# A change to a kernel

A Trainium2 kernel in raw Bass. Each change is traced through the code before it is run; then its result is given, and at the end why.

## The inputs

From the reference program:

~~~python
D_MODEL = 1024
BATCH = 1
SEQ = 1024
DEPTH = 2
N_MIXERS = 2
ROPE_THETA = 500000.0
NORM_EPS = 1e-6
Q_BLOCK = 128
MLA_HEADS = 16
MLA_Q_LORA = 384
MLA_KV_LORA = 256
MLA_NOPE = 64
MLA_ROPE = 32
MLA_V = 64
MLA_QK = MLA_NOPE + MLA_ROPE
MLA_DOWN = MLA_Q_LORA + MLA_KV_LORA + MLA_ROPE
DIFF_HEADS = 8
DIFF_HEAD_DIM = 64
DIFF_V = 2 * DIFF_HEAD_DIM
DIFF_ROPE = DIFF_HEAD_DIM // 4
DIFF_QK_WIDTH = DIFF_HEADS * 2 * DIFF_HEAD_DIM
DIFF_V_WIDTH = DIFF_HEADS * DIFF_V
DIFF_QKV = 2 * DIFF_QK_WIDTH + DIFF_V_WIDTH
D_FF = 2816
CONV_WIDTH = 3
N_MLA_LAYERS = (DEPTH + N_MIXERS - 1) // N_MIXERS
N_DIFF_LAYERS = DEPTH // N_MIXERS
kernel_name = 'hybrid_mla_diffattn_convffn_encoder'
_drawn_inputs = setup_inputs
def setup_inputs(seed: int = 0) -> dict:
    key = jax.random.key(seed)
    ks = jax.random.split(key, 24)
    f32 = jnp.float32
    def dense(k, lead, fan_in, fan_out):
        return jax.random.normal(k, lead + (fan_in, fan_out), f32) * fan_in ** -0.5
    def gain(k, shape):
        return 1.0 + 0.02 * jax.random.normal(k, shape, f32)
    na, nb = (N_MLA_LAYERS,), (N_DIFF_LAYERS,)
    return {
        'x': jax.random.normal(ks[0], (BATCH, SEQ, D_MODEL), f32),
        'positions': jnp.broadcast_to(jnp.arange(SEQ, dtype=jnp.int32), (BATCH, SEQ)),
        'attn_norm_g': gain(ks[1], (DEPTH, D_MODEL)),
        'ffn_norm_g': gain(ks[2], (DEPTH, D_MODEL)),
        'final_norm_g': gain(ks[3], (D_MODEL,)),
        'mla_w_down': dense(ks[4], na, D_MODEL, MLA_DOWN),
        'mla_q_norm_g': gain(ks[5], na + (MLA_Q_LORA,)),
        'mla_kv_norm_g': gain(ks[6], na + (MLA_KV_LORA,)),
        'mla_w_uq': dense(ks[7], na, MLA_Q_LORA, MLA_HEADS * MLA_QK),
        'mla_w_ukv': dense(ks[8], na, MLA_KV_LORA, MLA_HEADS * (MLA_NOPE + MLA_V)),
        'mla_w_o': dense(ks[9], na, MLA_HEADS * MLA_V, D_MODEL),
        'diff_w_qkv': dense(ks[10], nb, D_MODEL, DIFF_QKV),
        'diff_lam_q1': 0.1 * jax.random.normal(ks[11], nb + (DIFF_HEAD_DIM,), f32),
        'diff_lam_k1': 0.1 * jax.random.normal(ks[12], nb + (DIFF_HEAD_DIM,), f32),
        'diff_lam_q2': 0.1 * jax.random.normal(ks[13], nb + (DIFF_HEAD_DIM,), f32),
        'diff_lam_k2': 0.1 * jax.random.normal(ks[14], nb + (DIFF_HEAD_DIM,), f32),
        'diff_w_o': dense(ks[15], nb, DIFF_V_WIDTH, D_MODEL),
        'ffn_w_up': dense(ks[16], (DEPTH,), D_MODEL, 2 * D_FF),
        'ffn_conv_w': jax.random.normal(ks[17], (DEPTH, CONV_WIDTH, 2 * D_FF), f32) * CONV_WIDTH ** -0.5,
        'ffn_conv_b': 0.02 * jax.random.normal(ks[18], (DEPTH, 2 * D_FF), f32),
        'ffn_w_down': dense(ks[19], (DEPTH,), D_FF, D_MODEL),
    }
def setup_inputs(seed=0):
    import zlib
    import numpy as np
    out = dict(_drawn_inputs(seed))
    spreads = {}
    factors = {'final_norm_g': 26.928,
     'mla_q_norm_g': 8.0,
     'mla_kv_norm_g': 8.0,
     'diff_lam_k2': 146.992,
     'ffn_norm_g': 8.0,
     'diff_lam_q1': 14.074,
     'diff_lam_k1': 38.126,
     'diff_lam_q2': 25.392,
     'ffn_conv_b': 8.0,
     'diff_w_qkv': 3.197,
     'diff_w_o': 3.214}
    for name, (base, spread) in spreads.items():
        noise = np.random.default_rng([zlib.crc32(name.encode()), seed]).standard_normal(out[name].shape)
        drawn = base * np.exp(spread * noise) if base else spread * noise
        out[name] = __import__('jax').numpy.asarray(drawn.astype(out[name].dtype))
    for name, factor in factors.items():
        out[name] = (out[name] * factor).astype(out[name].dtype)
    return out
~~~

## The kernel

This version passes the check below. Parts that the changes do not touch are left out, as marked.

~~~python
import math
from contextlib import ExitStack
import numpy as np
import concourse.bass as bass
from concourse import mybir
F32 = mybir.dt.float32
F32R = mybir.dt.float32r
I32 = mybir.dt.int32
ACT = mybir.ActivationFunctionType
ALU = mybir.AluOpType
AX_X = mybir.AxisListType.X
P = 128
D_MODEL = 1024
SEQ = 1024
HALF = 512
KT = D_MODEL // P
QT = SEQ // P
NORM_EPS = 1e-6
ROPE_THETA = 500000.0
MLA_HEADS, MLA_NOPE, MLA_ROPE, MLA_V = 16, 64, 32, 64
MLA_QK = MLA_NOPE + MLA_ROPE
MLA_Q_LORA, MLA_KV_LORA = 384, 256
CQ, CKV = MLA_Q_LORA // P, MLA_KV_LORA // P
MLA_UNITS = CQ + CKV + 1
MLA_SCALE = MLA_QK ** -0.5
DIFF_HEADS, DIFF_DIM = 8, 64
# ... lines 27 to 39 left out
V_COLS = V_CONV_B + 2 * 2 * FT
KB = 1024
HX_AT = 28928
# ... lines 43 to 48 left out
PARTS_AT = LOCAL_LO_AT + 6 * KB
CONV_AT = PARTS_AT + 6 * KB
# ... lines 51 to 54 left out
LATENT_FACTOR_AT = LATENT_AT + 20 * KB
# ... lines 56 to 61 left out
C_COLS = C_ROPE + 4
# ... lines 63 to 71 left out
def need(eng, sem, count):
    if isinstance(count, int) and count <= 0:
        return
    eng.wait_ge(sem, count)
def flat(ap):
    return ap.rearrange("p a n -> p (a n)")
def by_half(buf, first=0):
    return lambda k, half: buf[:, first + k, half * HALF:(half + 1) * HALF]
class Norm:
    def __init__(self, sem, tag, n, width, stat, per_tile=False):
        self.n, self.width, self.stat, self.per_tile = n, width, stat, per_tile
        self.steps = [(k, h) for k in range(n) for h in range(2)] if per_tile else \
# ... lines 84 to 90 left out
    def sum_in(self, x, sq, acc, psum_sum, x_ready=None, sq_total=None):
        self.x, self.sq, self.acc, self.psum_sum, self.x_ready = x, sq, acc, psum_sum, x_ready
        self.sq_total = self.n if sq_total is None else sq_total
    def scale_in(self, x, gain, hi, lo, scaled, psum_rstd, x_ready=None):
        self.x, self.gain, self.hi, self.lo = x, gain, hi, lo
# ... lines 96 to 117 left out
def norm_act(act, nm, between=None):
    for i, (k, half) in enumerate(nm.steps):
# ... lines 120 to 142 left out
    cols = slice(half * HALF, (half + 1) * HALF)
# ... lines 144 to 146 left out
    last = k - len(nm.scaled)
# ... lines 148 to 155 left out
    for k, half in nm.steps:
# ... lines 157 to 162 left out
def norm_pool(pool, nm, between=None):
    for i, (k, half) in enumerate(nm.steps):
# ... lines 165 to 168 left out
def norm_sum(pe, nm, ones, added=None):
    pe.wait_ge(nm.sq_added, nm.n if added is None else added)
    for t in range(QT):
        mm = pe.matmul(nm.psum_sum[:, t:t + 1], nm.acc[:, t * P:(t + 1) * P], ones[:, 0:1],
                       start=(t == 0), stop=(t == QT - 1), skip_group_check=True)
    mm.then_inc(nm.sq_summed, 1)
def norm_sum_halves(pe, nm, ones, others, left):
    last = nm.sq[(nm.n - 1) % len(nm.sq)]
    parts = ((nm.acc, 1, nm.sq_added, others), (nm.acc, 0, nm.sq_added, left), (last, 1, nm.sq_ready, None))
    for i, (squares, half, ready, count) in enumerate(parts):
# ... lines 179 to 197 left out
        self.nm, self.x, self.hh, self.hl, self.gain = nm, x, hh, hl, gain
# ... lines 199 to 202 left out
        self.total = space[:, 0, :]
# ... lines 204 to 230 left out
    def __init__(self, sem, tag, space, used=None, count=lambda n: n, total=0):
        self.raw, self.hi, self.lo = space
        self.total = total
        self.loaded, self.hi_done, self.lo_done = sem(tag + "_loaded"), sem(tag + "_hi_done"), sem(tag + "_lo_done")
        self.used, self.count = used or sem(tag + "_used"), count
def weight_space(sb, tag, tiles=KT):
    return [sb(tag + part, [P, tiles, P], dt) for part, dt in (("_raw", F32), ("_hi", F32R), ("_lo", F32R))]
class Ahead:
    def __init__(self, slots, sources):
        self.slots, self.sources = slots, sources
    def load(self, sp, old):
        for w, last, source in zip(self.slots, old, self.sources):
            if last:
                sp.wait_ge(last.hi_done, last.total)
                sp.wait_ge(last.lo_done, last.total)
            sp.dma_start(w.raw[:], source).then_inc(w.loaded, 16)
    def split_high(self, act, old):
        act.wait_ge(old[0].used, old[0].count(old[0].total))
        for w in self.slots:
            split_high(act, w, 0)
    def split_low(self, pool):
        for w in self.slots:
            split_low(pool, w, 0)
# ... lines 254 to 257 left out
def split_high(act, w, n, used=None):
    act.wait_ge(w.loaded, 16 * (n + 1))
    if not (isinstance(n, int) and n == 0):
        act.wait_ge(w.used, w.count(n) if used is None else used)
    act.activation(w.hi[:], w.raw[:], ACT.Copy).then_inc(w.hi_done, 1)
def split_low(pool, w, n):
    pool.wait_ge(w.hi_done, n + 1)
    pool.tensor_tensor(w.lo[:], w.raw[:], w.hi[:].bitcast(F32), ALU.subtract).then_inc(w.lo_done, 1)
def wait_weight(pe, w, n):
    pe.wait_ge(w.hi_done, n + 1)
    pe.wait_ge(w.lo_done, n + 1)
def three_passes(pe, out, w_hi, w_lo, x_hi, x_lo, start, stop):
    pe.matmul(out, w_hi, x_hi, start=start, stop=False)
    pe.matmul(out, w_hi, x_lo, start=False, stop=False)
    return pe.matmul(out, w_lo, x_hi, start=False, stop=stop)
# ... lines 273 to 277 left out
        self.steps = 0
# ... lines 279 to 301 left out
def rope_pool(pool, r, latent_table, diff_tables):
    for value, table in ((1.0, latent_table[:]), (1.0, diff_tables[0]), (0.0, diff_tables[1])):
        pool.memset(table, value).then_inc(r.filled, 1)
def rope_sines(act, r, cst, tables, which):
    sign = cst[:, C_ROPE + 3:C_ROPE + 4]
    for i in which:
        table, to, rows = tables[i]
        act.activation(table[to, :], r.ang[rows, :], ACT.Sin, scale=sign[rows, :]).then_inc(r.table_done, 1)
def rope_tables(latent_table, diff_tables):
    parts = [(latent_table, slice(64, P), slice(64, P))]
# ... lines 312 to 319 stand in the diff
        def sem(name):
            return nc.alloc_semaphore(name=tag + name)
        o_raw = sb("o_raw", [P, KT, SEQ], F32) if outputs is None else outputs
        x_loaded, x_spilled = sem("x_loaded"), sem("x_spilled")
        o_loaded = [sem(f"o_loaded{k}") for k in range(KT)] if outputs is None else None
# ... lines 325 to 331 stand in the diff
        third = [nc.alloc_sbuf_tensor_at(tag + "third" + part, [P, KT, P], dt, offset=at) for part, dt, at in
                 (("_raw", F32, third_at[0]), ("_hi", F32R, third_at[1]), ("_lo", F32R, third_at[1] + 4 * KB))]
        slots = slots + [WeightSlot(sem, "third", third)]
        left_ready = sem("left_ready")
        total = c.enter_context(nc.psum_tensor(tag + "total", [P, SEQ], F32))
# ... lines 337 to 342 stand in the diff
            rstd = c.enter_context(nc.psum_tensor(tag + "rstd", [P, SEQ], F32))
            nm.scale_in(lambda k: o_raw[:, k, :], lambda k: 1.0 - LAM_INIT,
                        by_half(hh), by_half(hl), [q[:] for q in scaled],
                        [rstd[:], total[:]], x_ready=lambda e, k: e.wait_ge(o_loaded[k], 16))
        block = c.enter_context(nc.Block())
        @block.sync
        def _(sp):
            if outputs is None:
                for k in range(KT):
                    sp.dma_start(o_raw[:, k, :], attn_dram[k]).then_inc(o_loaded[k], 16)
# ... lines 353 to 366 left out
        def _(act):
# ... lines 368 to 377 stand in the diff
                act.activation(sq[m % 2][:], out_norm.x(m), ACT.Square).then_inc(out_norm.sq_ready, 1)
            def split(m):
                split_high(act, slots[m % 3], m // 3)
# ... lines 381 to 396 left out
        def _(pool):
# ... lines 398 to 402 left out
            ahead.split_low(pool)
        @block.vector
        def _(dve):
# ... lines 406 to 417 stand in the diff
                dve.tensor_tensor(x[:, m, :], x[:, m, :], acc[m % 2][:], ALU.add).then_inc(out_added, 1)
            def add_last(half):
# ... lines 420 to 422 left out
                else:
                    dve.wait_ge(slots[(KT - 1) % 3].used, (KT - 1) // 3 + 1)
                xm = x[:, KT - 1, cols]
                dve.tensor_tensor(xm, xm, acc[1][:, cols], ALU.add).then_inc(out_added, 1)
# ... lines 427 to 444 left out
        def _(pe):
            ident = cst[:, C_IDENT:C_IDENT + P]
            if normed:
# ... lines 448 to 464 stand in the diff
                        column(s, half, k)
                for k, half in steps[-2:]:
                    parts_ready(k, half)
                for s in range(2):
                    for k, half in steps[-2:]:
                        mm = column(s, half, k)
                    mm.then_inc(slots[s].used, 1)
# ... lines 472 to 486 left out
        self.hi_done, self.lo_done, self.total, self.used, self.count = hi_done, lo_done, total, used, count
# ... lines 488 to 510 left out
        def sem(name):
            return nc.alloc_semaphore(name=f"up{layer}_{name}")
# ... lines 513 to 517 left out
        value = [at("value_hi", [P, KT, P], F32R, PARTS_AT), at("value_lo", [P, KT, P], F32R, CONV_AT + 4 * KB)]
        first, second = slice(0, 4), slice(4, 8)
        self.hi, self.lo = [{"A11": spaces[0][i][:, first, :], "A12": spaces[0][i][:, second, :],
                             "S3": spaces[1][i][:, first, :], "A22": spaces[1][i][:, second, :],
                             "S1": local[:, 0], "S2": local[:, 1], "S4": local[:, 2]}
                            for i, local in ((1, local_hi), (2, local_lo))]
# ... lines 524 to 527 left out
        first, second = slice(0, 4), slice(4, 8)
        gate, value = self.raw[par]
# ... lines 530 to 548 left out
class UpAhead:
    def __init__(self, blocks, up_dram):
        self.blocks, self.up_dram = blocks, up_dram
    def load(self, sp, old):
        for s in range(2):
            sp.wait_ge(old[s].hi_done, old[s].total)
            sp.wait_ge(old[s].lo_done, old[s].total)
            sp.dma_start(self.blocks.raw[0][s], self.up_dram[s]).then_inc(self.blocks.plain[s].loaded, 16)
        for s in range(2):
            sp.dma_start(self.blocks.raw[1][s], self.up_dram[2 + s]).then_inc(self.blocks.raw_loaded[1], 16)
    def split_high(self, act, old):
        split_high(act, self.blocks.plain[1], 0)
        act.wait_ge(self.blocks.summed, 3)
        for name in ("S4", "S2", "S1"):
            block_high(act, self.blocks, 1, 1, name)
        act.wait_ge(old[0].used, old[0].count(old[0].total))
        split_high(act, self.blocks.plain[0], 0)
    def split_low(self, pool):
        add_sums(pool, self.blocks, 1, 1, 32)
        split_low(pool, self.blocks.plain[1], 0)
        for name in ("S4", "S2", "S1"):
            block_low(pool, self.blocks, 1, 1, name)
        split_low(pool, self.blocks.plain[0], 0)
def ffn_phase(nc, layer, x, x_out, x_dram, y_dram, up_dram, down_dram, vecs, cst, ones, nm, out_norm, unscaled, blocks, spaces,
              ahead):
    tag = f"ffn{layer}_"
    with ExitStack() as c:
        def at(name, shape, dt, offset):
            return nc.alloc_sbuf_tensor_at(tag + name, shape, dt, offset=offset)
        def sem(name):
            return nc.alloc_semaphore(name=tag + name)
# ... lines 580 to 586 left out
        ps = c.enter_context(nc.psum_tensor(tag + "ps", [P, 8 * HALF], F32))
# ... lines 588 to 590 left out
        BANK_D, BANK_F, BANK_B, BANK_E = range(4, 8)
# ... lines 592 to 594 left out
        value = ps[:, BANK_D * HALF:(BANK_F + 1) * HALF]
# ... lines 596 to 1090 left out
        def sem(name):
            return nc.alloc_semaphore(name=tag + name)
# ... lines 1093 to 1099 left out
        slots = slots + [WeightSlot(sem, "third", third)]
# ... lines 1101 to 1105 left out
        total, spare = psum("total", HALF), psum("spare", HALF)
        rstd = psum("rstd", SEQ)
        total_cols = total[:, 0:QT]
        nm = Norm(sem, "mn", KT, D_MODEL, stat[0])
# ... lines 1110 to 1119 left out
        nm.psum_rstd = [rstd[:]]
# ... lines 1121 to 1310 left out
class ValueWeights:
    def __init__(self, nc, source):
        def sem(name):
            return nc.alloc_semaphore(name="values_" + name)
        self.source = source
        self.hi = nc.alloc_sbuf_tensor_at("values_hi", [P, CKV, MLA_HEADS * MLA_V], F32R, offset=VALUE_HI_AT)
        self.raw = nc.alloc_sbuf_tensor_at("values_raw", [P, CKV, MLA_HEADS * MLA_V], F32, offset=VALUE_LO_AT)
        self.lo = nc.alloc_sbuf_tensor_at("values_lo", [P, CKV, MLA_HEADS * MLA_V], F32R, offset=VALUE_LO_AT)
# ... lines 1319 to 1321 left out
    def split_high(self, act):
        act.wait_ge(self.loaded, 16)
        act.activation(self.hi[:], self.raw[:], ACT.Copy).then_inc(self.hi_done, 1)
# ... lines 1325 to 1331 stand in the diff
    Q_PARTS = ({0: (0, 0, 2), 2: (0, 2, 3), 4: (1, 0, 2), 6: (1, 2, 3)}, {0: (0, 0, 3), 2: (1, 0, 3)})
    Q_SLOTS = ((2, 6), (0, 2))
    V_SLOTS, K_SLOTS, ODD_KEY_SLOT, Q_SPLIT, K_SPLIT = (0, 4), (4, 6), 1, 3, 5
    VALUE_UNITS = 2 * QT
    with ExitStack() as c:
        def sb(name, shape, dt):
            return c.enter_context(nc.sbuf_tensor(tag + name, shape, dt))
        def sem(name):
            return nc.alloc_semaphore(name=tag + name)
        def psum(name, cols):
            return c.enter_context(nc.psum_tensor(tag + name, [P, cols], F32))
# ... lines 1343 to 1348 left out
        pt_hi = [sb(f"pt_hi{i}", [P, QT, 2 * P], F32R) for i in range(2)]
        pt_lo = [sb(f"pt_lo{i}", [P, QT, 2 * P], F32R) for i in range(2)]
# ... lines 1351 to 1357 left out
        o_ps, proj_ps = psum("o", HALF), psum("proj", HALF)
        scores_ready, max_ready, shift_ready, exp_done, inv_ready, probs_scaled = [
            sem(n) for n in ("scores_ready", "max_ready", "shift_ready", "exp_done", "inv_ready",
                             "probs_scaled")]
        turned, pt_hi_done, pt_lo_done, o_ready, o_part_done, o_added = [
            sem(n) for n in ("turned", "pt_hi_done", "pt_lo_done", "o_ready", "o_part_done",
                             "o_added")]
        proj_taken, proj_act, q_hi_done, q_lo_done, v_zero, passed_on = [
            sem(n) for n in ("proj_taken", "proj_act", "q_hi_done", "q_lo_done", "v_zero",
                             "passed_on")]
        v_hi_done, v_lo_done, odd_key_hi, odd_key_lo = [
            sem(n) for n in ("v_hi_done", "v_lo_done", "odd_key_hi", "odd_key_lo")]
        key_turned, key_summed, key_hi, key_lo = [
# ... lines 1371 to 1376 stand in the diff
            return 3 * h + (2 + half)
        def head_values(h, parity):
            return outputs[:, bass.ds((h - parity) // 2, 1), :].rearrange("p a (k m) -> p (a k) m", m=P) \
# ... lines 1380 to 1407 left out
        def _(act):
# ... lines 1409 to 1427 left out
            def turn_back(n, t, pair):
# ... lines 1429 to 1431 left out
                for half in range(2):
                    act.wait_ge(turned, 2 * n + (half + 1))
                    act.activation(pt[:, 4 * half:4 * half + 4, (t % 2) * P:(t % 2 + 1) * P],
                                   turn_ps[half][:].rearrange("p (k m) -> p k m", m=P),
                                   ACT.Copy).then_inc(pt_hi_done, 1)
            def take_o(p):
                act.wait_ge(o_ready, p + 1)
                act.activation(o_part[0:64, :], o_ps[64:P, 0:2 * P], ACT.Copy).then_inc(o_part_done, 1)
            def head(h, parity, first, last):
# ... lines 1441 to 1456 stand in the diff
                if scores and parity == 0 and t == ODD_KEY_SLOT:
                    take_odd_key(h)
                if scores and parity == 0 and t in V_SLOTS:
                    b = V_SLOTS.index(t)
                    take_v(h + b, b)
                if scores and more and parity == 1 and t in K_SLOTS:
# ... lines 1463 to 1470 stand in the diff
                if t == Q_SPLIT:
                    split_high(act, wq[parity], (h - parity) // 2 + 1, use_q(h, parity, 1) + 1)
                elif parity == 0:
                    split_high(act, wk, h // 2 + 1, use_k(h, 1) + 1)
            def values_out(j):
                act.wait_ge(values_ready, j + 1)
                act.activation(*value_tiles(j), ACT.Copy).then_inc(values_act, 1)
# ... lines 1478 to 1500 left out
        def _(pool):
# ... lines 1502 to 1506 left out
            def head(h, parity, first, last):
                for t in range(HT):
# ... lines 1509 to 1517 left out
                    if not last and t in Q_SLOTS[parity]:
                        low_q(h + 1, 1 - parity, Q_SLOTS[parity].index(t))
                    if parity == 0 and t == ODD_KEY_SLOT:
                        low_odd_key(h)
# ... lines 1522 to 1527 stand in the diff
                        if t == K_SPLIT and parity == 0:
                            split_low(pool, wk, h // 2 + 1)
            def low_odd_key(h):
# ... lines 1531 to 1536 stand in the diff
                                   v[parity][:, :, MLA_V:2 * MLA_V].bitcast(F32), ALU.subtract).then_inc(v_lo_done, 1)
            norm_low(pool, nkv, 0, 1, nkv.lo_even)
            low_q(0, 0, 0)
            for b in range(2):
# ... lines 1541 to 1547 stand in the diff
                dve.wait_ge(proj_ready, use_q(h, parity, half) + 1)
                need(dve, q_lo_done, 2 * h + half)
# ... lines 1550 to 1557 left out
            def add_output(h, parity, t):
                p = 4 * h + (t - LAG_V) // 2
                rows = 64 * (parity if t >= LAG_V else 1 - parity)
                q0 = ((t - LAG_V) // 2) % 4 * 2 * P
                tile = pair_of(h, parity) - (t < LAG_V and parity == 0)
                dve.wait_ge(o_part_done, p + 1)
                out = flat(outputs[:, bass.ds(tile, 1), q0:q0 + 2 * P])
                dve.tensor_tensor(out[rows:rows + 64, :], o_ps[0:64, 0:2 * P],
                                  o_part[0:64, :], ALU.add).then_inc(o_added, 1)
            def slot(h, parity, t, n, first, scores, more):
# ... lines 1568 to 1574 left out
                                      ALU.mult).then_inc(shift_ready, 1)
                if not (first and t == 0) and (scores or t == 0):
# ... lines 1577 to 1582 stand in the diff
                    for half in range(2):
                        dve.wait_ge(pt_hi_done, 2 * m + (half + 1))
# ... lines 1585 to 1591 stand in the diff
                    dve.wait_ge(v_lo_done, h + 2)
                    add_output(h, parity, LAG_V)
# ... lines 1594 to 1631 left out
        def _(pe):
            def project(w, content, base, total, half, free, first=0, end=None):
# ... lines 1634 to 1641 left out
                if end == total:
                    mm.then_inc(proj_ready, 1)
            def give_q(h, parity, half, first=0, end=CQ):
# ... lines 1645 to 1650 stand in the diff
                    if t == 0:
                        if parity == 0:
# ... lines 1653 to 1661 left out
                    for half in range(2):
                        cols = slice(half * HALF, (half + 1) * HALF)
                        mm = three_passes(pe, s_ps[t % 2][:, cols], q_hi[parity][:, q0:q0 + P],
# ... lines 1665 to 1670 stand in the diff
                    if first and t == LAG_T:
                        pe.wait_ge(values_act, QT)
                        pe.wait_ge(values_dve, QT)
                    for half in range(2):
                        need(pe, pt_lo_done, 2 * m + (half - 1))
                        for k in range(4):
                            key = (4 * half + k) * P
# ... lines 1678 to 1699 stand in the diff
                    give_k(h + 1, K_SLOTS.index(t))
            def head(h, parity, first, last):
                for t in range(HT):
                    slot(h, parity, t, HT * h + t, first, True, not last)
            def value_unit(j):
                key = (j // 2) * P
                cols = slice(HALF * (j % 2), HALF * (j % 2) + HALF)
                if j == 0:
                    pe.wait_ge(value.hi_done, 1)
# ... lines 1709 to 1742 left out
                value_unit(j)
            pairs(pe, head)
# ... lines 1745 to 1751 stand in the diff
    proj_ready = sem("mat_proj_ready")
    wq = [WeightSlot(sem, f"mat_wq{b}", [part[:, first:first + CQ, :] for part in weight_spaces[0]], proj_ready,
                     lambda n: 6 * n, total=MLA_HEADS // 2) for b, first in ((0, 0), (1, CQ + CKV))]
    wk = WeightSlot(sem, "mat_wk", [part[:, CQ:CQ + CKV, :] for part in weight_spaces[0]], proj_ready)
    value = ValueWeights(nc, value_dram)
    with ExitStack() as c:
        def sb(name, shape, dt):
            return c.enter_context(nc.sbuf_tensor(name, shape, dt))
# ... lines 1760 to 1766 stand in the diff
            factor = nc.alloc_sbuf_tensor_at("mdn_factor", [P, SEQ], F32, offset=LATENT_FACTOR_AT)
# ... lines 1768 to 1774 stand in the diff
    LAG_V = 5
    HT = QT
    with ExitStack() as c:
        def sb(name, shape, dt):
            return c.enter_context(nc.sbuf_tensor(tag + name, shape, dt))
        def sem(name):
            return nc.alloc_semaphore(name=tag + name)
        def psum(name, cols):
            return c.enter_context(nc.psum_tensor(tag + name, [P, cols], F32))
        pt = sb("pt", [P, 4, QT, 2 * P], F32R)
        pt_hi, pt_lo = [pt[:, i] for i in (0, 1)], [pt[:, i] for i in (2, 3)]
        wkv, wq = slots
# ... lines 1787 to 1793 left out
        factor = sb("factor", [P, SEQ], F32)
# ... lines 1795 to 1805 left out
        s_ps = [psum(f"s{i}", SEQ) for i in range(2)]
        turn_ps = [psum(f"turn{i}", HALF) for i in range(2)]
        o_ps, proj_ps = psum("o", HALF), psum("proj", HALF)
        (scores_ready, max_ready, exp_done, inv_ready, ratio_ready, eps_ready, mixed) = [
            sem(n) for n in ("scores_ready", "max_ready", "exp_done", "inv_ready", "ratio_ready",
                             "eps_ready", "mixed")]
        (turned, pt_hi_done, pt_lo_done, o_ready, o_taken, o_stored, x_stored) = [
            sem(n) for n in ("turned", "pt_hi_done", "pt_lo_done", "o_ready", "o_taken", "o_stored",
                             "x_stored")]
# ... lines 1815 to 1822 left out
        nm.acc, nm.psum_sum, nm.psum_rstd = unscaled.total, s_ps[1][:, 0:QT], [s_ps[1][:]]
# ... lines 1824 to 2261 left out
            def values(h, parity, t):
                p, b = 4 * h + (t - LAG_V) // 2, ((t - LAG_V) // 2) % 2
                pe.wait_ge(pt_lo_done, 4 * p + 4)
                if t == LAG_V:
                    need(pe, sums_taken, h)
                    pe.wait_ge(proj_taken, bank(h, TURN1) + 1)
                need(pe, o_taken, p)
                for k in range(QT):
                    tile = v_tile(k, parity if t >= LAG_V else 1 - parity)
                    mm = three_passes(pe, o_ps[:, 0:2 * P], v_hi[:, tile, :], v_lo[:, tile, :],
                                      pt_hi[b][:, k, :], pt_lo[b][:, k, :], k == 0, k == QT - 1)
                mm.then_inc(o_ready, 1)
# ... lines 2274 to 2390 left out
def encoder_trunk(nc, x, pos, vecs_in, consts_in, mla_down, mla_q, mla_keys, mla_values, mla_o, up0, down0, diff_qkv,
# ... lines 2392 to 2396 left out
    with ExitStack() as c:
        def sb(name, shape, dt):
            return c.enter_context(nc.sbuf_tensor(name, shape, dt))
        vecs, cst, ones = sb("vecs", [P, V_COLS], F32), sb("cst", [P, C_COLS], F32), sb("ones", [P, 1], F32)
        spaces = [weight_space(sb, f"weights{i}") for i in range(2)]
        def slots(tag, totals, used=None, counts=(lambda n: n, lambda n: n)):
            return [WeightSlot(lambda n: nc.alloc_semaphore(name=n), f"{tag}_w{i}", spaces[i], used, counts[i],
# ... lines 2404 to 2414 stand in the diff
        ffn0_norm, diff_norm, ffn1_norm, final_norm = [
# ... lines 2416 to 2418 left out
        up_blocks = [UpBlocks(nc, layer, spaces) for layer in range(2)]
# ... lines 2420 to 2422 left out
        hh, hl = sb("hh", [P, KT, SEQ], F32R), sb("hl", [P, KT, SEQ], F32R)
        def x_in(layer):
            return nc.alloc_sbuf_tensor_at(f"x_in{layer}", [P, KT, SEQ], F32, offset=X_IN_AT)
# ... lines 2426 to 2432 stand in the diff
                                lambda k: vecs[:, V_ATTN_G + KT * DIFF_LAYER + k:V_ATTN_G + KT * DIFF_LAYER + k + 1])
# ... lines 2434 to 2464 left out
    values = ukv[:, :, MLA_NOPE:].reshape(CKV, P, MLA_HEADS * MLA_V).transpose(1, 0, 2)
# ... lines 2466 to 2501 left out
    down, q_heads, key_pairs, values = pack_mla(w["mla_w_down"][0], w["mla_w_uq"][0], w["mla_w_ukv"][0])
# ... lines 2503 to 2523 left out
~~~

## The check

Each version is built for the chip and then run in the instruction-level simulator with its race detector on. The run must end, and the outputs must be finite and agree with the reference within bounds. A version can fail by a data race, a semaphore race, a deadlock, NaN or inf, wrong values, a read of memory that it has not written, or a refusal by the build. The simulator fills memory that was never written with NaN and refuses most reads of bytes that still belong to an earlier tile.

## Change 1, to the kernel above

~~~diff
--- before.py
+++ after.py
@@ -312,8 +312,9 @@
     for rows, table in ((slice(0, 32), diff_tables[0]), (slice(32, 64), diff_tables[1])):
         parts += [(table, slice(q, q + 32), rows) for q in (0, 64)]
     return parts
+EARLY_SPLITS, EARLY_PRODUCTS = 5, 2
 def project_phase(nc, tag, x, hh, hl, w_dram, cst, ones, attn_dram, outputs, x_dram, spill_dram, nm, out_norm, slots,
-                  ahead):
+                  ahead, acc=None, early=None):
     with ExitStack() as c:
         def sb(name, shape, dt):
             return c.enter_context(nc.sbuf_tensor(tag + name, shape, dt))
@@ -325,7 +326,8 @@
         o_hi, o_lo = sem("o_hi"), sem("o_lo")
         out_added = sem("out_added")
         warm = nc.alloc_sbuf_tensor_at(tag + "warm", [P, 1], F32, offset=WARM_AT if outputs is None else THIRD_RAW_AT - 4 * KB)
-        acc = [c.enter_context(nc.psum_tensor(f"{tag}acc{s}", [P, SEQ], F32)) for s in range(2)]
+        if acc is None:
+            acc = [c.enter_context(nc.psum_tensor(f"{tag}acc{s}", [P, SEQ], F32)) for s in range(2)]
         sq = [sb(f"sq{i}", [P, SEQ], F32) for i in range(2)]
         sq_acc = sb("sq_acc", [P, SEQ], F32)
         third_at = (THIRD_RAW_AT, THIRD_HI_AT) if outputs is None else (THIRD_RAW_AT, X_OUT_AT + 20 * KB)
@@ -337,6 +339,7 @@
         out_norm.sum_in(lambda k: flat(x[:, bass.ds(k, 1), :]), [q[:] for q in sq], sq_acc[:], total[:, 0:QT],
                         sq_total=KT + 1)
         normed = nm is not None
+        own_splits = [(k, half) for half in range(2) for k in range(KT)][EARLY_SPLITS:]
         if normed:
             scaled = [nc.alloc_sbuf_tensor_at(f"{tag}scaled{i}", [P, SEQ], F32, offset=RAW_AT + 4 * SEQ * i)
                       for i in range(3)]
@@ -368,10 +371,9 @@
             if normed:
                 norm_act(act, nm)
             else:
-                for k in range(KT):
-                    act.activation(hh[:, k, 0:HALF], o_raw[:, k, 0:HALF], ACT.Copy).then_inc(o_hi, 1)
-                for k in range(KT):
-                    act.activation(hh[:, k, HALF:SEQ], o_raw[:, k, HALF:SEQ], ACT.Copy).then_inc(o_hi, 1)
+                for k, half in own_splits:
+                    cols = slice(half * HALF, (half + 1) * HALF)
+                    act.activation(hh[:, k, cols], o_raw[:, k, cols], ACT.Copy).then_inc(o_hi, 1)
             act.activation(warm[:], ones[:, 0:1], ACT.Sqrt)
             def square(m):
                 act.wait_ge(out_added, m + 1)
@@ -406,12 +408,11 @@
             if normed:
                 norm_dve(dve, nm)
             else:
-                for half in range(2):
-                    for k in range(KT):
-                        cols = slice(half * HALF, (half + 1) * HALF)
-                        dve.wait_ge(o_hi, KT * half + k + 1)
-                        dve.tensor_tensor(hl[:, k, cols], o_raw[:, k, cols], hh[:, k, cols].bitcast(F32),
-                                          ALU.subtract).then_inc(o_lo, 1)
+                for i, (k, half) in enumerate(own_splits):
+                    cols = slice(half * HALF, (half + 1) * HALF)
+                    dve.wait_ge(o_hi, i + 1)
+                    dve.tensor_tensor(hl[:, k, cols], o_raw[:, k, cols], hh[:, k, cols].bitcast(F32),
+                                      ALU.subtract).then_inc(o_lo, 1)
             dve.wait_ge(x_loaded, 16)
             def add(m):
                 dve.wait_ge(slots[m % 3].used, m // 3 + 1)
@@ -448,17 +449,18 @@
                 norm_spread(pe, nm, ident)
             def column(m, half, k):
                 w, cols = slots[m % 3], slice(half * HALF, (half + 1) * HALF)
-                return three_passes(pe, acc[m % 2][:, cols], w.hi[:, k, :], w.lo[:, k, :], hh[:, k, cols], hl[:, k, cols],
+                high, low = early if early and half == 0 and k < EARLY_SPLITS else (hh, hl)
+                return three_passes(pe, acc[m % 2][:, cols], w.hi[:, k, :], w.lo[:, k, :], high[:, k, cols], low[:, k, cols],
                                     k == 0, k == KT - 1)
             def first_units():
                 for s in range(2):
                     wait_weight(pe, slots[s], 0)
-                steps = nm.steps if normed else [(k, half) for half in range(2) for k in range(KT)]
+                steps = nm.steps if normed else [(k, half) for half in range(2) for k in range(KT)][EARLY_PRODUCTS:]
                 def parts_ready(k, half):
                     if normed:
                         norm_wait(pe, nm, k, half)
-                    else:
-                        pe.wait_ge(o_lo, KT * half + k + 1)
+                    elif (k, half) in own_splits:
+                        pe.wait_ge(o_lo, own_splits.index((k, half)) + 1)
                 for k, half in steps[:-2]:
                     parts_ready(k, half)
                     for s in range(2):
@@ -1325,7 +1327,7 @@
     def split_low(self, pool):
         pool.wait_ge(self.hi_done, 1)
         pool.tensor_tensor(self.lo[:], self.raw[:], self.hi[:].bitcast(F32), ALU.subtract).then_inc(self.lo_done, 1)
-def mla_attention_phase(nc, lat, table, q_dram, key_dram, cst, outputs, s_ps, factor, nkv, value, wq, wk, proj_ready, ahead):
+def mla_attention_phase(nc, lat, table, q_dram, key_dram, cst, outputs, s_ps, factor, nkv, value, wq, wk, proj_ready, ahead, early):
     tag = "mat_"
     LAG_T, LAG_V = 2, 5
     HT = QT
@@ -1371,6 +1373,8 @@
             sem(n) for n in ("key_turned", "key_summed", "key_hi", "key_lo")]
         values_ready, values_act, values_dve = [sem(n) for n in ("values_ready", "values_act", "values_dve")]
         value_banks = [turn_ps[0], turn_ps[1], o_ps]
+        early_hh, early_hl = early
+        early_hi, early_lo = sem("early_hi"), sem("early_lo")
         def use_q(h, parity, half):
             return 3 * h + parity + half
         def use_k(h, half):
@@ -1441,16 +1445,24 @@
                 for t in range(HT):
                     n = HT * h + t
                     slot(h, parity, t, n, first, scores=True, more=not last)
+            def early_high(k):
+                act.wait_ge(o_added, 8 * k + 8)
+                act.activation(early_hh[:, k, 0:HALF], outputs[:, k, 0:HALF], ACT.Copy).then_inc(early_hi, 1)
             def slot(h, parity, t, n, first, scores, more):
+                if not scores and t == 1:
+                    take_o(4 * h + (t - LAG_V) // 2)
                 if not (first and t < LAG_T) and (scores or t < LAG_T):
                     turn_back(n - LAG_T, (t - LAG_T) % HT, 4 * h + (t - LAG_T) // 2)
+                if not scores and t == 1:
+                    for k in range(EARLY_PRODUCTS, EARLY_SPLITS):
+                        early_high(k)
                 if scores:
                     col = parity * HT + t
                     act.wait_ge(shift_ready, n + 1)
                     need(act, turned, 2 * n - 6)
                     act.activation(probs[t % 4][:], s_ps[t % 2][:], ACT.Exp, bias=shift[:, col:col + 1],
                                    scale=MLA_SCALE, accum_out=row_sum[:, col:col + 1]).then_inc(exp_done, 1)
-                if t % 2 == 1 and not (first and t < LAG_V):
+                if t % 2 == 1 and not (first and t < LAG_V) and (scores or t != 1):
                     take_o(4 * h + (t - LAG_V) // 2)
                 if scores and more and t in Q_SLOTS[parity]:
                     take_q(h + 1, 1 - parity, Q_SLOTS[parity].index(t))
@@ -1463,8 +1475,12 @@
                     take_k(h + 1, K_SLOTS.index(t))
                 if scores and more and t in (Q_SPLIT, K_SPLIT):
                     split_next(h, parity, t)
-                if scores and not more and t == 7:
-                    ahead.split_high(act, (wq[0],))
+                if scores and not more and t in (1, 2):
+                    if t == 1:
+                        act.wait_ge(wq[0].used, wq[0].count(wq[0].total))
+                    split_high(act, ahead.slots[t - 1], 0)
+                if scores and not more and t in (3, 4):
+                    early_high(t - 3)
             def split_next(h, parity, t):
                 if isinstance(h, int) and h + 2 >= MLA_HEADS:
                     return
@@ -1522,6 +1538,10 @@
                     if parity == 0 and t in V_SLOTS:
                         b = V_SLOTS.index(t)
                         low_v(h + b, b)
+                    if last and t in (2, 3):
+                        split_low(pool, ahead.slots[t - 2], 0)
+                    if last and t in (4, 5):
+                        early_low(t - 4)
                     if not (isinstance(h, int) and h + 2 >= MLA_HEADS):
                         if t == Q_SPLIT:
                             split_low(pool, wq[parity], (h - parity) // 2 + 1)
@@ -1531,6 +1551,10 @@
                 pool.wait_ge(odd_key_hi, h // 2 + 1)
                 pool.tensor_tensor(lat.key_lo[1][0:64, :], k32[0:64, :], lat.key_hi[1][0:64, :].bitcast(F32),
                                    ALU.subtract).then_inc(odd_key_lo, 1)
+            def early_low(k):
+                pool.wait_ge(early_hi, k + 1)
+                pool.tensor_tensor(early_hl[:, k, 0:HALF], outputs[:, k, 0:HALF], early_hh[:, k, 0:HALF].bitcast(F32),
+                                   ALU.subtract).then_inc(early_lo, 1)
             def low_v(h, parity):
                 pool.wait_ge(v_hi_done, h + 1)
                 pool.tensor_tensor(v[parity][:, :, 2 * MLA_V:3 * MLA_V], head_values(h, parity),
@@ -1541,7 +1565,8 @@
                 pool.memset(v[b][:, :, 0:MLA_V].bitcast(F32), 0.0).then_inc(v_zero, 1)
             low_q(0, 0, 1)
             pairs(pool, head)
-            ahead.split_low(pool)
+            for k in range(EARLY_PRODUCTS, EARLY_SPLITS):
+                early_low(k)
         @block.vector
         def _(dve):
             def take_q(h, parity, half):
@@ -1577,6 +1602,8 @@
                     col = (parity * HT + t - 1) % (2 * HT)
                     dve.wait_ge(exp_done, n)
                     dve.reciprocal(inv_sum[:, col:col + 1], row_sum[:, col:col + 1]).then_inc(inv_ready, 1)
+                if not scores and t == 1:
+                    add_output(h, parity, t)
                 if not (first and t < LAG_T) and (scores or t < LAG_T):
                     m, tm = n - LAG_T, (t - LAG_T) % HT
                     b = (tm // 2) % 2
@@ -1585,7 +1612,7 @@
                         part = (slice(None), slice(4 * half, 4 * half + 4), slice((tm % 2) * P, (tm % 2 + 1) * P))
                         dve.tensor_tensor(pt_lo[b][part], turn_ps[half][:].rearrange("p (k m) -> p k m", m=P),
                                           pt_hi[b][part].bitcast(F32), ALU.subtract).then_inc(pt_lo_done, 1)
-                if t % 2 == 1 and not (first and t < LAG_V) and not (parity == 0 and t == LAG_V):
+                if t % 2 == 1 and not (first and t < LAG_V) and not (parity == 0 and t == LAG_V) and (scores or t != 1):
                     add_output(h, parity, t)
                 if parity == 0 and t == LAG_V + 1:
                     dve.wait_ge(v_hi_done, h + 2)
@@ -1645,6 +1672,31 @@
                 project(wq[parity], (h - parity) // 2, 0, CQ, half, use_q(h, parity, half), first, end)
             def give_k(h, half):
                 project(wk, h // 2, CQ, CKV, half, use_k(h, half))
+            def values(h, parity, t, first):
+                p = 4 * h + (t - LAG_V) // 2
+                b = ((t - LAG_V) // 2) % 2
+                pe.wait_ge(pt_lo_done, 4 * p + 4)
+                if t == LAG_V:
+                    pe.wait_ge(v_lo_done, h + 1)
+                if first and t == LAG_V:
+                    pe.wait_ge(v_zero, 2)
+                need(pe, o_added, p)
+                vh = v[parity if t >= LAG_V else 1 - parity]
+                for k in range(QT):
+                    pe.matmul(o_ps[:, 0:2 * P], vh[:, k, MLA_V:3 * MLA_V], pt_hi[b][:, k, :],
+                              start=(k == 0), stop=False)
+                    mm = pe.matmul(o_ps[:, 0:2 * P], vh[:, k, 0:2 * MLA_V], pt_lo[b][:, k, :],
+                                   start=False, stop=(k == QT - 1))
+                mm.then_inc(o_ready, 1)
+            def early_products():
+                for w in ahead.slots:
+                    wait_weight(pe, w, 0)
+                pe.wait_ge(exp_done, HT * MLA_HEADS)
+                for k in range(EARLY_PRODUCTS):
+                    pe.wait_ge(early_lo, k + 1)
+                    for s, w in enumerate(ahead.slots):
+                        three_passes(pe, s_ps[s][:, 0:HALF], w.hi[:, k, :], w.lo[:, k, :], early_hh[:, k, 0:HALF],
+                                     early_hl[:, k, 0:HALF], k == 0, False)
             def slot(h, parity, t, n, first, scores, more):
                 if scores:
                     q0 = t * P
@@ -1665,6 +1717,8 @@
                                           q_lo[parity][:, q0:q0 + P], lat.key_hi[parity][:, cols],
                                           lat.key_lo[parity][:, cols], True, True)
                     mm.then_inc(scores_ready, 1)
+                if not scores and t == 1:
+                    values(h, parity, t, first)
                 if not (first and t < LAG_T) and (scores or t < LAG_T):
                     m, tm = n - LAG_T, (t - LAG_T) % HT
                     pe.wait_ge(probs_scaled, m + 1)
@@ -1678,22 +1732,10 @@
                             mm = pe.transpose(turn_ps[half][:, k * P:(k + 1) * P],
                                               probs[tm % 4][:, key:key + P], cst[:, C_IDENT:C_IDENT + P])
                         mm.then_inc(turned, 1)
-                if t % 2 == 1 and not (first and t < LAG_V):
-                    p = 4 * h + (t - LAG_V) // 2
-                    b = ((t - LAG_V) // 2) % 2
-                    pe.wait_ge(pt_lo_done, 4 * p + 4)
-                    if t == LAG_V:
-                        pe.wait_ge(v_lo_done, h + 1)
-                    if first and t == LAG_V:
-                        pe.wait_ge(v_zero, 2)
-                    need(pe, o_added, p)
-                    vh = v[parity if t >= LAG_V else 1 - parity]
-                    for k in range(QT):
-                        pe.matmul(o_ps[:, 0:2 * P], vh[:, k, MLA_V:3 * MLA_V], pt_hi[b][:, k, :],
-                                  start=(k == 0), stop=False)
-                        mm = pe.matmul(o_ps[:, 0:2 * P], vh[:, k, 0:2 * MLA_V], pt_lo[b][:, k, :],
-                                       start=False, stop=(k == QT - 1))
-                    mm.then_inc(o_ready, 1)
+                if not scores and t == 1:
+                    early_products()
+                if t % 2 == 1 and not (first and t < LAG_V) and (scores or t != 1):
+                    values(h, parity, t, first)
                 if scores and more and t in Q_PARTS[parity]:
                     give_q(h + 1, 1 - parity, *Q_PARTS[parity][t])
                 if scores and more and parity == 1 and t in K_SLOTS:
@@ -1745,7 +1787,7 @@
             for t in range(LAG_V - 1):
                 slot(MLA_HEADS, 0, t, HT * MLA_HEADS + t, False, False, False)
 def latent_attention(nc, space, weight_spaces, x_dram, pos_dram, vecs_dram, consts_dram, down_dram, q_dram, key_dram, value_dram, table_dram,
-                     vecs, cst, ones, ahead):
+                     vecs, cst, ones, s_ps, ahead, early):
     def sem(name):
         return nc.alloc_semaphore(name=name)
     slots = [WeightSlot(sem, f"mdn_w{i}", weight_spaces[i], total=(2, 3)[i]) for i in range(2)]
@@ -1760,7 +1802,6 @@
         lat = Latent(sb)
         table = sb("lat_table", [P, SEQ], F32)
         stat = nc.alloc_sbuf_tensor_at("lat_stat", [P, QT], F32, offset=LATENT_STAT_AT + 64)
-        s_ps = [c.enter_context(nc.psum_tensor(f"lat_s{i}", [P, SEQ], F32)) for i in range(2)]
         nkv = Norm(sem, "kvn", CKV, MLA_KV_LORA, stat)
         with nc.sbuf_tensor("mdn_hh", [P, KT, SEQ], F32R) as hh, nc.sbuf_tensor("mdn_hl", [P, KT, SEQ], F32R) as hl:
             raw = nc.alloc_sbuf_tensor_at("mdn_raw", [P, CQ + CKV, SEQ], F32, offset=LATENT_AT)
@@ -1768,7 +1809,7 @@
             mla_down_phase(nc, space, hh, hl, down_dram, x_dram, pos_dram, vecs_dram, consts_dram, table_dram, vecs, cst, ones, lat, table,
                            raw, factor, s_ps, nkv, value, slots, Ahead([wq[0], wk, wq[1]], [q_dram[0], key_dram[0], q_dram[1]]))
         mla_attention_phase(nc, lat, table, q_dram, key_dram, cst, space, s_ps, factor, nkv, value, wq, wk,
-                            proj_ready, ahead)
+                            proj_ready, ahead, early)
 def diff_attention_phase(nc, x, hh, hl, w_dram, table_dram, lam_dram, x_dram, attn_dram, vecs, cst, ones, nm, unscaled, pending,
                          o_norm, slots, proj_ready, ahead):
     tag = "dif_"
@@ -2404,11 +2445,14 @@
                                totals[i]) for i in range(2)]
         mo = slots("mo", (3, 3))
         heads_scope = ExitStack()
+        outer_banks = [heads_scope.enter_context(nc.psum_tensor(f"outer{i}", [P, SEQ], F32)) for i in range(2)]
+        early = [nc.alloc_sbuf_tensor_at("early_" + n, [P, KT, SEQ], F32R, offset=at)
+                 for n, at in (("hh", HX_AT), ("hl", HX_AT + 32 * KB))]
         heads_space = heads_scope.enter_context(nc.sbuf_tensor("heads", [P, KT, SEQ], F32, side="right"))
         with nc.cleanup_on_exit():
             latent_attention(nc, heads_space, spaces, x, pos, vecs_in, consts_in, mla_down, mla_q, mla_keys, mla_values, table_dram,
-                             vecs, cst, ones,
-                             Ahead(mo, (mla_o[0], mla_o[1])))
+                             vecs, cst, ones, outer_banks,
+                             Ahead(mo, (mla_o[0], mla_o[1])), early)
         def norm(name, width=D_MODEL, per_tile=False):
             stat = sb(name + "_stat", [P, QT * KT if per_tile else QT], F32)
             return Norm(lambda n: nc.alloc_semaphore(name=n), name, KT, width, stat, per_tile)
@@ -2426,7 +2470,7 @@
         xs = x_in(0)
         with nc.cleanup_on_exit():
             project_phase(nc, "mo_", xs, hh, hl, mla_o, cst, ones, None, heads_space, x, x_spill, None, ffn0_norm,
-                          mo, UpAhead(up_blocks[0], up0))
+                          mo, UpAhead(up_blocks[0], up0), outer_banks, early)
         heads_scope.close()
         with nc.sbuf_tensor("x_first", [P, KT, SEQ], F32) as x_first:
             unscaled = Unscaled(diff_norm, lambda n: nc.alloc_semaphore(name=n), x_first, hh, hl,
~~~

### Trace

1. Hunks in the diff's order.
- `EARLY_SPLITS, EARLY_PRODUCTS = 5, 2`; `project_phase` gains `acc`, `early`.
- `acc` is allocated only when none is passed.
- `own_splits`: 11 of the 16 (k, half) pairs, from (5,0).
- ACT and DVE splits loop over `own_splits`; `o_hi`, `o_lo` reach 11.
- `column` reads `early` for half 0, k < 5; `steps` drops (0,0), (1,0).
- `mla_attention_phase` gains `early_hh`, `early_hl`, semaphores `early_hi`, `early_lo`.
- ACT: `early_high`; tail `take_o` moved; weight splits moved from t == 7 to t = 1, 2.
- Pool: `split_low` at t = 2, 3 of the last head; `early_low`; `ahead.split_low` removed.
- DVE: tail `add_output` at t = 1 moved ahead.
- PE: `values` factored out; `early_products` writes `s_ps[s][:, 0:HALF]`.
- `s_ps` becomes `outer_banks`, also the `acc` of the "mo_" projection; `early` is placed at `HX_AT` and `HX_AT + 32 * KB`.

2. PSUM space. `outer_banks` are 2 × [128, 1024] fp32, 4 banks, replacing `lat_s`. Attention adds `o_ps`, `proj_ps` and two `turn_ps`, at most the 4 banks it had before. The projection holds `acc` (4) and `total` (2): 6 of 8.

3. Accumulation across the phase boundary. `early_products` issues k = 0 with `start` true into `s_ps[0]` and `s_ps[1]`, columns 0:512, one bank each; k = 1 adds. In the projection `steps` begins at (2,0), `column(s, 0, 2)` has `k == 0` false and adds into `acc[s]`, the same tensor. Does another start clear those bits? The tail slots have `scores` False, so no score matmul follows, and half 1 starts in the next bank. The Trainium skill, PSUM — Partial Sum Buffer, states that a first matmul clears the written bits of its own 2 KiB bank only. The partial sums stand.

4. Overwrite of the scores. The last `Exp` reads are n = 126 (`s_ps[0]`) and n = 127 (`s_ps[1]`). `pe.wait_ge(exp_done, HT * MLA_HEADS)` waits for 128, all of them. The max reads precede `shift_ready`, which each `Exp` waits for. Closed by that wait.

5. Counts of `o_added`. `add_output` has p = 4h + (t − 5)//2, four per head; pair tile k holds heads 2k, 2k+1, p = 8k … 8k+7, complete at 8k + 8. `early_high(0)` at h = 15, t = 3 waits for 8; `early_high(4)` waits for 40; both counts are long passed. `early_hi`: 1, 2 at t = 3, 4, then 3, 4, 5 in the tail. Pool waits k + 1 for k = 0, 1 at t = 4, 5 and k = 2, 3, 4 after `pairs`. The counts match; each semaphore has one incrementing engine.

6. Tail at h = 16, t = 1: p = 64 − 2 = 62. PE `values` needs `pt_lo_done` ≥ 252 (n up to 125, done by DVE at h = 15, t = 7) and `o_added` ≥ 62 (p = 61, same slot). ACT `take_o(62)` needs `o_ready` 63, given by that call; DVE `add_output` needs `o_part_done` 63. The transposes of m = 127 need `pt_lo_done` 253, 254, from m = 126 at tail t = 0. `early_products` needs `early_lo` 2, from Pool at t = 5. At t = 3, p = 63 needs 256, reached after `turn_back(127)`. No cycle appears.

7. Moved weight splits. The old `Ahead.split_high` waited `old[0].used` for `count(total)` = 48; the new code keeps that wait at t = 1. Uses run to `use_k(15, 1)` = 47, issued by PE at h = 14, t = 6, so 48 arrives before h = 15. `split_high` waits `w.loaded` 16, from `Ahead.load`, which waits only on the old slots' `hi_done`, `lo_done`; the sync block is left out. Pool waits `hi_done` 1 for each slot; the projection's `wait_weight(pe, slots[s], 0)` sees the same totals. No wait is lost.

8. `own_splits` and the second caller. The slice is unconditional, but with `normed` true the ACT, DVE and PE branches use `nm`, and `early` is None, so `column` takes `(hh, hl)`. For "mo_": (5,0) is index 0, waits `o_lo` 1; (7,1) is index 10, waits 11. Steps (2,0) … (4,0) wait for nothing; their data comes from the previous block, whose closing order is not printed.

9. Where `early` lies. `early_hh` spans bytes 28928 to 61696, `early_hl` 61696 to 94464; k-tile k, half 0 is 2048 bytes at 4096k. Written ranges: 28928–47360 and 61696–80128, in pieces. What else lives there? Left-side allocations before attention: `vecs`, `cst`, `ones`, and `spaces` = 2 × 3 × 4096 = 24576 bytes. That leaves at most 4352 bytes for the small tensors and the later norm stats, which fits the name: `HX_AT` is where `hh` lands after `latent_attention` has freed its space. During attention the `sb` allocations that follow `spaces` are `Latent(sb)`, `lat_table` (4 KiB), then the attention buffers.

10. Are those bytes live at h = 15? `early_high(0)` writes at t = 3, `early_high(1)` at t = 4, while PE still reads `lat.key_hi[parity]`, `lat.key_lo[parity]`, `q_hi[parity]`, `v[parity]`, `probs`, `pt_hi`. Tensors of head parity 0 and the latent projections' inputs are dead after `proj_ready` 48 and the scores of head 14. The only wait in `early_high` is `o_added`; ACT has also passed `wq[0].used` ≥ 48 and `shift_ready` for n = 123, which order it after the projections and the parity-0 scores. The class `Latent` and most of the buffer list (lines 1343 to 1348 and 1351 to 1357) are left out, so the owner of those bytes cannot be named.

11. Ownership in the projection. PE reads k < 5, half 0 as `early_hh`, the name that wrote them. ACT writes `hh[:, 5..7, 0:512]` and all of half 1; if `hh` sits at `HX_AT` these are disjoint from the early bytes, and `column` never reads `hh[:, k<5, 0:512]`, in `first_units` or for later m. Later phases write `hh` before reading it, by lines left out.

12. Operand legality. `early_high` copies fp32 to F32R on ACT from SBUF, like the `hh` copy. `early_low` runs on Pool with SBUF operands only, all starting at partition 0; the Trainium skill, GPSIMD Engine Reference, bars only PSUM here. Its cross-engine read is ordered by `early_hi`; `outputs` is ordered through `o_added` and `early_hi`.

13. Weighing. The printed counts, banks and waits all close. The riskiest new access is the `early_high` write at a fixed offset inside the attention phase's SBUF range; the printed ordering is `act.wait_ge(wq[0].used, ...)` and `shift_ready`, which covers dead latent tensors and not live ones. No printed line shows a live owner. Next is the overwrite of `s_ps`, closed by `exp_done` 128. The forecast is a pass, with a data race from overlap as the main alternative.

Verdict before the run: it passes the check (chance of passing: 62 in 100).

### Result

The version passed the check. It also gave the right result on a Trainium2 chip.

## Why change 1 passed

A near version read memory that it had not written, or went out of bounds:

~~~text
RuntimeError: Attempt to read data for sbuf tensor hh (id: 79) accessed memory that's potentially conflicting with
  - mat_early_hh_783 (line 1374, 
~~~

From that version to this one (the hunks that bear on the fault; 2 others are left out):

~~~diff
--- before.py
+++ after.py
@@ -315,5 +315,5 @@
 EARLY_SPLITS, EARLY_PRODUCTS = 5, 2
 def project_phase(nc, tag, x, hh, hl, w_dram, cst, ones, attn_dram, outputs, x_dram, spill_dram, nm, out_norm, slots,
-                  ahead):
+                  ahead, acc=None, early=None):
     with ExitStack() as c:
         def sb(name, shape, dt):
@@ -449,5 +450,6 @@
             def column(m, half, k):
                 w, cols = slots[m % 3], slice(half * HALF, (half + 1) * HALF)
-                return three_passes(pe, acc[m % 2][:, cols], w.hi[:, k, :], w.lo[:, k, :], hh[:, k, cols], hl[:, k, cols],
+                high, low = early if early and half == 0 and k < EARLY_SPLITS else (hh, hl)
+                return three_passes(pe, acc[m % 2][:, cols], w.hi[:, k, :], w.lo[:, k, :], high[:, k, cols], low[:, k, cols],
                                     k == 0, k == KT - 1)
             def first_units():
@@ -1326,5 +1328,5 @@
         pool.wait_ge(self.hi_done, 1)
         pool.tensor_tensor(self.lo[:], self.raw[:], self.hi[:].bitcast(F32), ALU.subtract).then_inc(self.lo_done, 1)
-def mla_attention_phase(nc, lat, table, q_dram, key_dram, cst, outputs, s_ps, factor, nkv, value, wq, wk, proj_ready, ahead):
+def mla_attention_phase(nc, lat, table, q_dram, key_dram, cst, outputs, s_ps, factor, nkv, value, wq, wk, proj_ready, ahead, early):
     tag = "mat_"
     LAG_T, LAG_V = 2, 5
@@ -1372,6 +1374,5 @@
         values_ready, values_act, values_dve = [sem(n) for n in ("values_ready", "values_act", "values_dve")]
         value_banks = [turn_ps[0], turn_ps[1], o_ps]
-        early_hh, early_hl = [nc.alloc_sbuf_tensor_at(tag + "early_" + n, [P, KT, SEQ], F32R, offset=at)
-                              for n, at in (("hh", HX_AT), ("hl", HX_AT + 32 * KB))]
+        early_hh, early_hl = early
         early_hi, early_lo = sem("early_hi"), sem("early_lo")
         def use_q(h, parity, half):
@@ -1787,5 +1788,5 @@
                 slot(MLA_HEADS, 0, t, HT * MLA_HEADS + t, False, False, False)
 def latent_attention(nc, space, weight_spaces, x_dram, pos_dram, vecs_dram, consts_dram, down_dram, q_dram, key_dram, value_dram, table_dram,
-                     vecs, cst, ones, ahead):
+                     vecs, cst, ones, s_ps, ahead, early):
     def sem(name):
         return nc.alloc_semaphore(name=name)
@@ -1810,5 +1810,5 @@
                            raw, factor, s_ps, nkv, value, slots, Ahead([wq[0], wk, wq[1]], [q_dram[0], key_dram[0], q_dram[1]]))
         mla_attention_phase(nc, lat, table, q_dram, key_dram, cst, space, s_ps, factor, nkv, value, wq, wk,
-                            proj_ready, ahead)
+                            proj_ready, ahead, early)
 def diff_attention_phase(nc, x, hh, hl, w_dram, table_dram, lam_dram, x_dram, attn_dram, vecs, cst, ones, nm, unscaled, pending,
                          o_norm, slots, proj_ready, ahead):
@@ -2446,9 +2446,12 @@
         mo = slots("mo", (3, 3))
         heads_scope = ExitStack()
+        outer_banks = [heads_scope.enter_context(nc.psum_tensor(f"outer{i}", [P, SEQ], F32)) for i in range(2)]
+        early = [nc.alloc_sbuf_tensor_at("early_" + n, [P, KT, SEQ], F32R, offset=at)
+                 for n, at in (("hh", HX_AT), ("hl", HX_AT + 32 * KB))]
         heads_space = heads_scope.enter_context(nc.sbuf_tensor("heads", [P, KT, SEQ], F32, side="right"))
         with nc.cleanup_on_exit():
             latent_attention(nc, heads_space, spaces, x, pos, vecs_in, consts_in, mla_down, mla_q, mla_keys, mla_values, table_dram,
-                             vecs, cst, ones,
-                             Ahead(mo, (mla_o[0], mla_o[1])))
+                             vecs, cst, ones, outer_banks,
+                             Ahead(mo, (mla_o[0], mla_o[1])), early)
         def norm(name, width=D_MODEL, per_tile=False):
             stat = sb(name + "_stat", [P, QT * KT if per_tile else QT], F32)
@@ -2468,5 +2471,5 @@
         with nc.cleanup_on_exit():
             project_phase(nc, "mo_", xs, hh, hl, mla_o, cst, ones, None, heads_space, x, x_spill, None, ffn0_norm,
-                          mo, UpAhead(up_blocks[0], up0))
+                          mo, UpAhead(up_blocks[0], up0), outer_banks, early)
         heads_scope.close()
         with nc.sbuf_tensor("x_first", [P, KT, SEQ], F32) as x_first:
~~~

The most fragile place is the hand-over of the early splits from attention to the "mo_" projection. `early_high` and `early_low` write k = 0 to 4, columns 0:512, and `own_splits` drops those five pairs, so nothing in the projection writes them under `hh` or `hl`.

The deciding rule is the checker's, visible in the message: most reads of bytes that still belong to an earlier tensor are refused, a matmul's read of its operand among them. The near version wrote the splits as `mat_early_hh` at `HX_AT` inside the attention phase, and `column` read them as `hh[:, k, cols]`. The printed part of the message names these two tensors. The first such read is likely step (2,0).

Here `early` is allocated in `encoder_trunk` and passed to both phases. The line `high, low = early if early and half == 0 and k < EARLY_SPLITS else (hh, hl)` makes PE read under the name that wrote. In the earlier passing kernel the plain `hh` read was safe because ACT wrote all 16 pairs under `hh`.

The near version also started its sums in `lat_s` and continued in a fresh `acc`; what that alone does is not run. `outer_banks` makes them one tensor. The Trainium skill, PSUM — Partial Sum Buffer, states that a first matmul clears only its own bank's written bits, so the k = 0, 1 sums survive. The chip run gave the right result.

The trace in hindsight. Step 7 names the wrong use: `use_k(15, 1)` is 3 * 15 + 3 = 48 and is never issued; index 47 is `use_q(15, 1, 1)`, given at h = 14, t = 6, so its conclusion about count 48 stands. Step 10 calls all tensors of head parity 0 dead after the scores of head 14, but `values` still reads `v[0]` at h = 15, t = 1 and 3. Neither slip changes the verdict. Step 11 decided it: PE reads k < 5, half 0 as `early_hh`, the name that wrote them. Steps 3 and 4 closed the PSUM hand-over. The byte ranges, the other semaphore counts and the tail indices recount as stated.

Step 9 guessed that `hh` lands at `HX_AT`; the message's conflict between `hh` and `mat_early_hh` shows that they overlap. Step 10, ranked riskiest, could not name the owner of the early bytes; the pass with the race detector on and the chip run settle it for this run. Steps 2, 7, 8, 10 and 11 rested partly on left-out lines: `turn_ps`, the sync block, the block's closing order, `Latent`, later writers of `hh`.

To carry over. When part of a phase's work is moved into the previous phase through a buffer at a fixed offset, check that every later read of those bytes uses the tensor name that wrote them, and that a PSUM sum carried across continues in the same tensor with no new start on its bank.
